# A change to a kernel

A Trainium2 kernel in raw Bass. Each change is traced through the code before it is run; then its result is given, and at the end why.

## The inputs

From the reference program:

~~~python
D_MODEL = 1024
BATCH = 1
SEQ = 2048
DEPTH = 2
DEC_BATCH = 8
DEC_SEQ = 1
PAST_LEN = 16384
PAGE_SIZE = 128
N_EVEN = (DEPTH + 1) // 2
N_ODD = DEPTH // 2
RMS_EPS = 1e-6
NORM_EPS = 1e-5
RET_HEADS = 4
RET_DK = D_MODEL // RET_HEADS // 2
RET_DV = D_MODEL // RET_HEADS
RET_QK_WIDTH = RET_HEADS * RET_DK
RET_V_WIDTH = RET_HEADS * RET_DV
RET_CHUNK = 128
ROPE_BASE = 10000.0
S5_GROUP = 16
S5_WIDTH = D_MODEL
S5_GROUPS = S5_WIDTH // S5_GROUP
S5_STATE = 64
S5_DT_MIN = 1e-3
S5_DT_MAX = 1e-1
HG_HEAD_DIM = 128
HG_WIDTH = D_MODEL
HG_HEADS = HG_WIDTH // HG_HEAD_DIM
HG_CHUNK = 64
MIX0_WIDTH = RET_V_WIDTH + S5_WIDTH
IN0_WIDTH = 2 * RET_QK_WIDTH + 2 * RET_V_WIDTH + 2 * S5_WIDTH
SPLIT0 = (RET_QK_WIDTH, 2 * RET_QK_WIDTH, 2 * RET_QK_WIDTH + RET_V_WIDTH,
          2 * RET_QK_WIDTH + 2 * RET_V_WIDTH, 2 * RET_QK_WIDTH + 2 * RET_V_WIDTH + S5_WIDTH)
IN1_WIDTH = 4 * HG_WIDTH
kernel_name = "retnet_s5_hgrn2_hybrid_step"
~~~

The reference program's inputs, by name, type and shape:

~~~text
x_prompt: float32 [1, 2048, 1024]
x_sample: float32 [8, 1, 1024]
state_ret: float32 [1, 8, 4, 128, 256]
state_s5_re: float32 [1, 8, 64, 64]
state_s5_im: float32 [1, 8, 64, 64]
state_hgrn: float32 [1, 8, 8, 128, 128]
norm_w: float32 [2, 1024]
final_norm_w: float32 [1024]
w_in0: float32 [1, 1024, 5120]
ret_gn_w: float32 [1, 1024]
s5_lam_re: float32 [1, 64, 64]
s5_lam_im: float32 [1, 64, 64]
s5_log_dt: float32 [1, 64]
s5_b_re: float32 [1, 64, 64, 16]
s5_b_im: float32 [1, 64, 64, 16]
s5_c_re: float32 [1, 64, 16, 64]
s5_c_im: float32 [1, 64, 16, 64]
s5_d: float32 [1, 1024]
s5_glu_w: float32 [1, 1024, 1024]
s5_glu_b: float32 [1, 1024]
w_out0: float32 [1, 2048, 1024]
w_in1: float32 [1, 1024, 4096]
hg_lower_bounds: float32 [2, 1024]
hg_norm_w: float32 [1, 1024]
w_out1: float32 [1, 1024, 1024]
~~~

## The kernel

This version passes the check below. Parts that the changes do not touch are left out, as marked.

~~~python
from contextlib import ExitStack, contextmanager
import concourse.bass as bass
from concourse import mybir
F32 = mybir.dt.float32
F32R = mybir.dt.float32r
ACT = mybir.ActivationFunctionType
ALU = mybir.AluOpType
P = 128
D = 1024
KD = D // P
T = 2048
NT = T // P
# ... lines 13 to 16 left out
CREDIT = 16
RMS_EPS, NORM_EPS = 1e-6, 1e-5
L8 = 8
NG = 64
NPAIR = NG // 2
GC = 16
NP = 64
HALF = T // 2
NTH = NT // 2
CHH = HALF // L8
UCH = NS + 1 + CHH + 1 + NS
YCH = UCH - NS - 1
XC = CHH + 1
COLS = (HALF + NS, HALF)
SHIFT = KD * (COLS[0] - COLS[1])
HBLOCKS = (((0, 344), (344, 344), (688, 344)), ((0, 512), (512, 512)))
# ... lines 33 to 39 stand in the diff
    shape[axis] = n
    return ap.broadcast_to(shape)
def pipelined(eng, front, back, count=NT):
# ... lines 43 to 51 left out
def semaphores(nc, tag):
    made = []
    def sem(name):
        made.append(nc.alloc_semaphore(name=f"{tag}_{name}"))
        return made[-1]
    yield sem
    nc.clear_and_free_semaphores(made)
    nc.all_engine_barrier()
SETUP_0 = 6
UP = 2
NU = NPAIR // UP
TURNED = ((5, 7, 9), (8,))
# ... lines 64 to 76 stand in the diff
    IN = NS + 1 + CHH
    STEPS = 17
    EV, BLKS = 4, 6
# ... lines 80 to 85 stand in the diff
        u_dram = scratch("u_s5", [2, KD, P // GC, L8, GC, UCH])
        kpad, kmat = scratch("kpad", [NG, GC, 2 * P]), scratch("kmat", [NG, P, P])
        wt_dram, g_dram = scratch("wt_s5", [NPAIR, P, 2, P]), scratch("g_s5", [NPAIR, P, 2, P])
        h_hi, h_lo = (by_half(sb(n, [P, KD, COLS[0]], F32R)) for n in ("h_hi", "h_lo"))
# ... lines 90 to 92 left out
        xt = [sb(f"xt{i}", [P, D]) for i in range(2)]
        xn = [sb(f"xn{i}", [P, D]) for i in range(2)]
        ident, wrow = sb("ident", [P, P]), sb("wrow", [P, D])
# ... lines 96 to 99 left out
        shared, held = sb("shared", [P, 9600]), [0]
        room = shared[:]
# ... lines 102 to 134 left out
        kt = [sb(f"kt{i}", [2 * GC, P]) for i in range(2)]
        h_last = sb("h_last", [P, 2, NPAIR])
        held[0] = 0
# ... lines 138 to 141 left out
        h_stack = in_x(UP, 2, YCH)
        y = [[in_x(2, YCH) for _ in range(UP)] for _ in range(2)]
        m_re, m_im, h_in, h_turned = (in_x(UP, 2, XC) for _ in range(4))
        ps = ctx.enter_context(nc.psum_tensor("p0_psum", [P, 8, BLK], F32))
        const_ld, s5_ld = sem("const_ld"), sem("s5_ld")
# ... lines 147 to 153 stand in the diff
             "w_lo_done", "blk_done", "ev_done", "zeroed", "waited"))
        slot_ld = [sem(f"slot_ld{i}") for i in range(2)]
# ... lines 156 to 161 stand in the diff
                              "wg_done", "w_done", "wt_mm", "wt_done", "k_mm", "k_done", "g_done", "x_mm",
                              "step_done", "hs_done", "y_mm", "y_done"))
        def tiles_of(hf):
# ... lines 165 to 169 left out
        def loads_of(no):
            return sum(slot_of(m) == slot_of(no) for m in range(no + 1))
        def tp_view(par, n):
# ... lines 173 to 182 stand in the diff
            def load_x(hf, t, tile, n):
                no = no_of(hf, t)
                last = max([m for m in range(no) if slot_of(m) == slot_of(no)], default=None)
                if last is not None:
                    sp.wait_ge(xn_done, last + 1)
                sp.dma_start(x_slots[slot_of(no)][0:n, :], x_in["x"][tile, :, :] if n == P else x_in["s"])\
                    .then_inc(x_ld[slot_of(no)], 16)
            load_x(0, *tiles_of(0)[0])
            sp.dma_start(wrow[:], a["norm_w"][0].unsqueeze(0).broadcast_to([P, D])).then_inc(const_ld, 16)
# ... lines 192 to 195 left out
            for par in range(2):
                sp.dma_start(w_raw[par][:], a["w_in0"][par]).then_inc(w_ld[par], 16)
# ... lines 198 to 220 left out
            def strips(hf, s0, n, job):
                def two(i):
                    for par in range(2):
# ... lines 224 to 243 left out
                        if job == "unit" and not (isinstance(i, int) and i == NU // 2 - 1):
                            sp.wait_ge(y_mm, i * 2 + (NU * hf + par + 3))
# ... lines 246 to 254 left out
            def kmats():
                sp.wait_ge(zero_st, 16)
                for e in range(2):
                    sp.wait_ge(k_st[e], 16 * (NPAIR // 2) + CREDIT)
                    sp.wait_ge(g_st[e], 16 * (NPAIR // 2) + CREDIT)
                    sp.wait_ge(wt_st[e], 16 * (NPAIR // 2) + CREDIT)
# ... lines 261 to 263 left out
            for s0, n, job in STRETCHES[0]:
                if job == "unit":
                    kmats()
                    for par in range(2):
                        sp.wait_ge(stored[par], stores_before(0, N_U + par))
                    sp.wait_ge(k_done, NPAIR + 2)
                    sp.wait_ge(kmat_st, 16 * L8)
                strips(0, s0, n, job)
            sp.wait_ge(hs_done, NU + 1)
            sp.dma_start(out_s, s_new[:]).then_inc(out_st, 16)
            for t in tiles_of(1):
                load_x(1, *t)
            for s0, n, job in STRETCHES[1]:
                if job == "unit":
# ... lines 278 to 288 stand in the diff
                with pool.Fori(0, N_P0 // 2) as i:
                    for par in range(2):
                        pool.wait_ge(w_ld[par], i * 16 + (16 * (N_P0 // 2) * hf + 16))
                        pool.wait_ge(blk_done, i * (6 - 2 * hf) + (blocks_before(hf, par) - (3, 2)[hf]))
                        pool.sem_inc(waited, 1)
                        pool.tensor_copy(w_hi[par][:], w_raw[par][:]).then_inc(w_hi_done, 1)
                        pool.wait_ge(w_hi_done, i * 2 + (N_P0 * hf + par + 1))
                        pool.tensor_tensor(w_lo[par][:], w_raw[par][:], w_hi[par][:].bitcast(F32),
                                           ALU.subtract).then_inc(w_lo_done, 1)
        @block.scalar
        def _(act):
            for par in range(2):
                act.sem_inc(stored[par], CREDIT)
                act.sem_inc(wt_st[par], CREDIT)
                act.sem_inc(y_st[par], CREDIT)
            act.sem_inc(ev_done, EV)
            act.sem_inc(wt_done, 2)
            act.sem_inc(y_done, 1)
# ... lines 307 to 316 left out
            def high(hf, t, tile, n):
                no, par = no_of(hf, t), no_of(hf, t) % 2
                act.wait_ge(tp_done, no + 1)
                if hf:
                    act.wait_ge(blk_done, blocks_before(0, N_P0 - 1) + min((t * P + n - 1 + SHIFT) // 344 + 1, 3))
                act.activation(h_hi[hf][:, :, t * P:t * P + n], tp_view(par, n), ACT.Copy).then_inc(hi_done, 1)
# ... lines 323 to 355 left out
            def strips(hf, s0, n, job):
                def two(i):
                    for par in range(2):
                        evict(hf, s0, i, par)
                        if job == "setup":
                            for e in range(2):
                                at = 2 * (s0 - SETUP_0) + 2 * par + e
                                act.wait_ge(wt_mm, i * 4 + (at + 1))
                                act.wait_ge(wt_st[e], i * 32 + (16 * (at // 2) + CREDIT))
# ... lines 365 to 368 left out
                        if job == "unit":
                            act.wait_ge(y_mm, i * 2 + (NU * hf + par + 3))
                            act.wait_ge(y_st[par], i * 64 + (64 * (NU // 2) * hf + CREDIT))
# ... lines 372 to 377 left out
            def unit_stores(half, i, par):
                at = i * 2 + (NU * half + par)
                act.wait_ge(y_done, at + 2)
                for jj in range(UP):
                    for c in range(2):
                        row = (2 * UP * par + 2 * jj + c) * GC
                        act.dma_start(y_dram[half, bass.ds(i * (4 * UP * GC) + row, GC), :, :]
                                     .rearrange("o t c -> t o c"), y[par][jj][:, c, :]).then_inc(y_st[par], 16)
# ... lines 386 to 395 left out
            for s0, n, job in STRETCHES[0]:
                strips(0, s0, n, job)
# ... lines 398 to 405 stand in the diff
                no, par = no_of(hf, t), no_of(hf, t) % 2
                dve.wait_ge(rms_done, no + 1)
# ... lines 408 to 412 left out
            def low(hf, t, tile, n):
                no, par = no_of(hf, t), no_of(hf, t) % 2
                dve.wait_ge(hi_done, no + 1)
                cols = slice(t * P, t * P + n)
                dve.tensor_tensor(h_lo[hf][:, :, cols], tp_view(par, n), h_hi[hf][:, :, cols].bitcast(F32),
                                  ALU.subtract).then_inc(lo_done, 1)
# ... lines 419 to 426 left out
            for par in range(2):
                dve.memset(out_flat[par], 0.0)
                dve.memset(w_apart[par][:], 0.0)
                dve.sem_inc(k_st[par], CREDIT)
                dve.sem_inc(g_st[par], CREDIT)
            dve.memset(zeros[:], 0.0).then_inc(zeroed, 1)
            dve.sem_inc(k_done, 2)
# ... lines 434 to 447 left out
            c1, c2 = 6.28125, 0.0019350051879882812
# ... lines 449 to 507 left out
            def further(k, jl, jn):
                shape = [P, jn, k]
# ... lines 510 to 578 left out
            def unit(half, i, par):
# ... lines 580 to 612 left out
                dve.wait_ge(y_mm, at + 2)
# ... lines 614 to 622 left out
                dve.tensor_copy(h_stack[:, :, :, XC:YCH], s_stack[:, pairs, :, :]).then_inc(hs_done, 1)
            def units(half):
                with dve.Fori(0, NU // 2) as i:
                    for par in range(2):
                        unit(half, i, par)
            for e in range(2):
                dve.wait_ge(wt_st[e], 16 * (NPAIR // 2) + CREDIT)
                dve.wait_ge(g_st[e], 16 * (NPAIR // 2) + CREDIT)
            dve.wait_ge(k_done, NPAIR + 2)
            link(dve.memset(h_in[:, :, :, 0], 0.0))
            dve.sem_inc(step_done, 1)
            dve.sem_inc(hs_done, 1)
# ... lines 635 to 640 stand in the diff
            pe.sem_inc(y_mm, 2)
            pe.sem_inc(k_mm, 2)
            pe.wait_ge(const_ld, 32)
            def prelude(hf):
                if hf:
                    pe.wait_ge(y_done, NU + 1)
# ... lines 647 to 654 left out
            def strip(hf, s0, i, par):
                pe.wait_ge(w_lo_done, i * 2 + (N_P0 * hf + s0 + par + 1))
                for b, (c0, n) in enumerate(HBLOCKS[hf]):
                    if s0 == 0 and par == 0:
                        pe.wait_ge(lo_done, min(no_of(hf, (c0 + n + P - 1) // P), no_of(hf, len(tiles_of(hf)))))
                    pe.wait_ge(ev_done, i * (6 - 2 * hf) + (blocks_before(hf, s0 + par) + b - BLKS + EV - 2))
# ... lines 661 to 666 left out
            def into(half, i, par):
                at = i * 2 + (NU * half + par)
                pe.wait_ge(slot_ld[par], i * 64 + (64 * (NU // 2) * half + 64))
                pe.wait_ge(hs_done, at + 1)
# ... lines 671 to 677 left out
            def out(half, i, par):
# ... lines 679 to 687 left out
                ins.then_inc(y_mm, 1)
            def strips(hf, s0, n, job):
                def two(i):
                    for par in range(2):
# ... lines 692 to 696 left out
                        if job == "setup":
                            for e in range(2):
# ... lines 699 to 706 left out
                                for c in range(2):
                                    ins = pe.matmul(ps[0:2 * GC, 6 + e, 0:P],
# ... lines 709 to 714 left out
            for s0, n, job in STRETCHES[0]:
                if job == "unit":
                    pe.wait_ge(wt_done, NPAIR + 2)
                    pe.wait_ge(k_done, NPAIR + 2)
                strips(0, s0, n, job)
# ... lines 720 to 731 stand in the diff
        def left(name, shape, dt=F32):
            return own_side.enter_context(nc.sbuf_tensor(f"rg_{name}", shape, dt))
        def right(name, shape, dt=F32):
            return strip_side.enter_context(nc.sbuf_tensor(f"rg_{name}", shape, dt, side="right"))
        staged, w_raw = left("staged", [P, 4, L8 * YCH]), left("w_raw", [P, 2, KD, P])
        zg, out = left("zg", [P, 2, COLS[0]]), left("out", [P, 2, COLS[0]])
        raw0, cross, o_nat = left("raw0", [P, 24, P]), left("cross", [P, 8, P]), left("o_nat", [P, RH, 2 * P])
        rot0, v_nat0, k_nat0 = left("rot0", [P, 8, P]), left("v_nat0", [P, RH, 2 * P]), left("k_nat0", [P, RH, P])
        state, gate0 = left("state", [P, RH, 2 * P]), left("gate0", [P, 8, P])
        rope0 = left("rope0", [P, 2, P])
        q_own, ident, eye8 = left("q_own", [P, RH, NS, NS]), left("ident", [P, P]), left("eye8", [P, NS, NS])
        gn_w, eps, bias = left("gn_w", [P, KD]), left("eps", [P, 1]), left("bias", [P, KD])
        stats0, mv0, std0, rstd0 = (left("stats0", [P, RH, 6]), left("mv0", [P, RH, 2]), left("std0", [P, RH]),
                                    left("rstd0", [P, RH]))
        h_hi, h_lo = (by_half(right(n, [P, KD, COLS[0]], F32R)) for n in ("h_hi", "h_lo"))
        w_hi0, w_lo0, w_hi1 = (right(n, [P, KD, P], F32R) for n in ("w_hi0", "w_lo0", "w_hi1"))
        raw1, rot1 = right("raw1", [P, 24, P]), right("rot1", [P, 8, P])
        w_lo1, v_nat1 = right("w_lo1", [P, KD, P], F32R), right("v_nat1", [P, RH, 2 * P])
        k_nat1, q_dec0, q_dec1, mask = (right(n, [P, RH, P]) for n in ("k_nat1", "q_dec0", "q_dec1", "mask"))
        q_decay, score, gate1 = right("q_decay", [P, RH, P]), right("score", [P, RH, P]), right("gate1", [P, 8, P])
        rope1 = right("rope1", [P, 2, P])
# ... lines 753 to 758 left out
        w_hi, w_lo = [w_hi0, w_hi1], [w_lo0, w_lo1]
        own_side.close()
        strip_side.close()
        def c_left(name, shape, dt=F32):
            return ctx.enter_context(nc.sbuf_tensor(f"c0_{name}", shape, dt))
        def c_right(name, shape, dt=F32):
            return ctx.enter_context(nc.sbuf_tensor(f"c0_{name}", shape, dt, side="right"))
# ... lines 766 to 779 left out
        def wo(part, k):
            top, low = (top_hi, low_hi) if part == 0 else (top_lo, low_lo)
# ... lines 782 to 796 left out
        c_const_ld = sem("c_const_ld")
        wo_ld, m_ld = [sem(f"wo_ld{i}") for i in range(len(slots))], [sem(f"m_ld{i}") for i in range(2)]
        x_ld, x_st, xn_st = ([sem(f"{n}{i}") for i in range(2)] for n in ("x_ld", "x_st", "xn_st"))
        wo_hi_done, wo_lo_done, m_hi_done, m_lo_done = (sem(n) for n in (
            "wo_hi_done", "wo_lo_done", "m_hi_done", "m_lo_done"))
        mm_done, sum_done, sq_done, rms_done, xr_done, xn_done, c_eps_set = (
            sem(n) for n in ("mm_done", "sum_done", "sq_done", "rms_done", "xr_done", "xn_done", "c_eps_set"))
        ident_ld, const_ld, bias_ld = sem("ident_ld"), sem("const_ld"), sem("bias_ld")
        ld, stored, w_ld, z_ld, g_stored = ([sem(f"{n}{i}") for i in range(2)] for n in (
            "ld", "stored", "w_ld", "z_ld", "g_stored"))
        y_ld = [sem(f"y_ld{i}") for i in range(4)]
        s_ld, s_stored, p_stored, s_read = [sem(f"s_ld{h}") for h in range(RH)], sem("s_stored"), sem("p_stored"), sem("s_read")
# ... lines 809 to 811 left out
        (cross_done, cos_done, rot_done, q_dec_done, vt_done, kt_done, v_done, k_done, sc_mm, sc_done, o_mm, st_mm,
         state_done, bn_done, mv_done, std_done, rstd_done, o_done, ot_done, silu_done, gate_done, mix_done, own_done,
         kv_mm, kv_done, kd_done) = (sem(n) for n in names)
        names = ("w_hi_done", "w_lo_done", "y_hi_done", "y_lo_done", "zs_done", "y_done", "pre_done", "blk_done",
                 "ev_done", "yg_done")
        (w_hi_done, w_lo_done, y_hi_done, y_lo_done, zs_done, y_done, pre_done, blk_done, ev_done, yg_done) = (
            sem(n) for n in names)
        N_CONST = 5
        LAST_A = KD - 1
        N_G = 2 * KD
        def half_of(g):
            return g // KD
# ... lines 824 to 830 stand in the diff
            return sum(32 if s < KD else 16 for s in range(g % 2, g, 2))
# ... lines 832 to 842 stand in the diff
                    body(i * 2 + par, i, par, P)
            body(NT, NT // 2, 0, NS)
        block = ctx.enter_context(nc.Block())
        @block.sync
        def _(sp):
# ... lines 848 to 855 left out
            def store(t):
                sp.wait_ge(mix_done, 2 * (t + 1))
                sp.dma_start(mix["z"][t, :, 0:8, :], gate[t % 2][:]).then_inc(stored[t % 2], 16)
            def load_row(hf, r):
                no = KD * hf + r
                if no >= 4:
                    sp.wait_ge(y_lo_done, no - 3)
                sp.dma_start(staged[:, r % 4, :], y_dram[hf, r * P:(r + 1) * P, :, :].rearrange("p t c -> p (t c)"))\
                    .then_inc(y_ld[r % 4], 16)
            def load_strip(g):
                if g >= 2:
                    sp.wait_ge(w_lo_done, g - 1)
                sp.dma_start(w_raw[:, g % 2], a["glu_w"][g % KD]).then_inc(w_ld[g % 2], 16)
            def load_gate(g):
                hf, s = half_of(g), 24 + g % KD
                if g >= 2:
                    sp.wait_ge(yg_done, block_no(g - 1, 0))
                sp.dma_start(zg[:, g % 2, 0:HALF].rearrange("p (t c) -> p t c", c=P),
                             z["z"][hf * NTH:(hf + 1) * NTH, :, s, :].rearrange("t p c -> p t c")).then_inc(z_ld[g % 2], 16)
                if hf == 0:
                    sp.dma_start(zg[:, g % 2, HALF:COLS[0]], z["zs"][:, s, :]).then_inc(z_ld[g % 2], 16)
            def store_strip(g):
                hf, s = half_of(g), KD + g % KD
                sp.wait_ge(yg_done, block_no(g + 1, 0))
                sp.dma_start(mix["z"][hf * NTH:(hf + 1) * NTH, :, s, :].rearrange("t p c -> p t c"),
                             out[:, g % 2, 0:HALF].rearrange("p (t c) -> p t c", c=P)).then_inc(g_stored[g % 2], 16)
                if hf == 0:
                    sp.dma_start(mix["zs"][:, s, :], out[:, g % 2, HALF:COLS[0]]).then_inc(g_stored[g % 2], 16)
            def load_row_out(k):
# ... lines 885 to 902 stand in the diff
                g = strip_of(k)
                if g == KD:
                    for r in range(4, KD):
                        load_row(1, r)
                if g >= 1:
                    store_strip(g - 1)
                    if g + 1 < N_G:
                        load_gate(g + 1)
                        load_strip(g + 1)
# ... lines 912 to 914 left out
                if k == NT:
                    sp.wait_ge(rot_done, NT)
                    sp.wait_ge(stored[0], 16)
                    for par in range(2):
                        sp.wait_ge(g_stored[par], store_count(KD + par))
                    sp.dma_start(m_raw[0][:], mix["z"][0, :, :, :]).then_inc(m_ld[0], 16)
                    sp.wait_ge(blk_done, block_no(N_G - 1, 0))
# ... lines 922 to 931 left out
                if g == KD:
                    sp.wait_ge(y_lo_done, 2 * KD)
                    for h in range(2):
                        sp.dma_start(s_state[h], a["ret_s0"][h]).then_inc(s_ld[h], 16)
            sp.wait_ge(w_lo_done, N_G)
            sp.dma_start(s_state[2], a["ret_s0"][2]).then_inc(s_ld[2], 16)
            sp.wait_ge(blk_done, block_no(N_G, 0))
# ... lines 939 to 974 left out
        def _(pool):
# ... lines 976 to 994 left out
            def gates(t, n):
                par = t % 2
                pool.wait_ge(silu_done, t + 1)
                if t >= 2:
                    pool.wait_ge(stored[par], 16 * (t // 2))
                pool.tensor_tensor(gate[par][:, :, 0:n], raw[par][:, 16:24, 0:n], bcast(gn_w[:], 2, n), ALU.mult)\
                    .then_inc(gate_done, 1)
            def split(g):
                par = g % 2
                pool.wait_ge(w_ld[par], 16 * (g // 2 + 1))
                if g >= 2:
                    pool.wait_ge(blk_done, block_no(g - 1, 0))
                pool.tensor_copy(w_hi[par][:], w_raw[:, par]).then_inc(w_hi_done, 1)
                pool.wait_ge(w_hi_done, g + 1)
                pool.tensor_tensor(w_lo[par][:], w_raw[:, par], w_hi[par][:].bitcast(F32), ALU.subtract)\
                    .then_inc(w_lo_done, 1)
# ... lines 1011 to 1017 stand in the diff
                    cosines(k, P)
                gates(k - 1, P)
                if g + 1 < N_G:
                    split(g + 1)
# ... lines 1022 to 1026 left out
            def tile(t, i, par, n):
                pool.wait_ge(m_hi_done, t + 1)
                pool.tensor_tensor(m_lo[par][:, :, 0:n], m_raw[par][:, :, 0:n],
                                   m_hi[par][:, :, 0:n].bitcast(F32), ALU.subtract).then_inc(m_lo_done, 1)
            tiles(pool, tile, 1)
        @block.scalar
        def _(act):
# ... lines 1034 to 1041 left out
            def strip_gate(g):
                v = zg[:, g % 2, 0:COLS[half_of(g)]]
                act.wait_ge(z_ld[g % 2], load_count(g))
                act.activation(v, v, ACT.Silu).then_inc(zs_done, 1)
            def sigmoid(g, b):
                c0, n = HBLOCKS[half_of(g)][b]
                act.wait_ge(blk_done, block_no(g, b) + 1)
                act.wait_ge(pre_done, g + 1)
                act.activation(out[:, g % 2, c0:c0 + n], ps[:, bank_of(g, b), 0:n], ACT.Sigmoid,
                               bias=bias[:, g % KD:g % KD + 1]).then_inc(ev_done, 1)
# ... lines 1052 to 1055 left out
            def high(hf, r):
                act.wait_ge(y_ld[r % 4], 16 * ((KD * hf + r) // 4 + 1))
                for c0, c1, l, s in row_views(hf, r):
                    ins = act.activation(h_hi[hf][:, r, c0:c1].rearrange("p (c t) -> p c t", t=l), s, ACT.Copy)
                    ins.then_inc(y_hi_done, 1)
            def high_row(k):
                if k == 0:
                    act.wait_ge(blk_done, block_no(N_G, 0))
                if k == EARLY:
                    act.wait_ge(mix_done, 2 * NT + 1)
                    act.wait_ge(s_stored, 16 * RH)
                act.wait_ge(wo_ld[slot_of(k)], 16 * slot_loads(k))
                act.activation(wo(0, k), slots[slot_of(k)], ACT.Copy).then_inc(wo_hi_done, 1)
# ... lines 1069 to 1082 stand in the diff
                    take_v(k, P)
                if g == KD:
                    for r in range(4, KD):
                        high(1, r)
                if g % KD:
                    sigmoid(g, 0)
                if k < NT:
# ... lines 1090 to 1109 stand in the diff
                    for r in range(4):
                        high(1, r)
            def store_own(h):
                act.wait_ge(kv_done, (h + 1) * (NS // 2))
                act.dma_start(out_s[h], s_state[h]).then_inc(s_stored, 16)
# ... lines 1115 to 1129 left out
            for par in range(2):
                act.sem_inc(x_st[par], CREDIT)
                act.sem_inc(xn_st[par], CREDIT)
# ... lines 1133 to 1136 left out
            def high(t, i, par, n=P):
                act.wait_ge(m_ld[par], i * 16 + 16)
                act.wait_ge(mm_done, t + 1)
                act.activation(m_hi[par][:, :, 0:n], m_raw[par][:, :, 0:n], ACT.Copy).then_inc(m_hi_done, 1)
# ... lines 1141 to 1170 left out
        def _(dve):
# ... lines 1172 to 1205 left out
            def low(hf, r):
                views = row_views(hf, r)
                dve.wait_ge(y_hi_done, 2 * min(KD * hf + r + 1, KD) + max(0, KD * hf + r + 1 - KD))
                for c0, c1, l, s in views:
                    ins = dve.tensor_tensor(h_lo[hf][:, r, c0:c1].rearrange("p (c t) -> p c t", t=l), s,
                                            h_hi[hf][:, r, c0:c1].bitcast(F32).rearrange("p (c t) -> p c t", t=l),
                                            ALU.subtract)
                ins.then_inc(y_lo_done, 1)
            def pre(g):
                hf, s, par = half_of(g), g % KD, g % 2
                n = COLS[hf]
                if g >= 2:
                    dve.wait_ge(g_stored[par], store_count(g))
                if s == 0:
                    dve.wait_ge(y_lo_done, KD * (hf + 1))
                dve.tensor_tensor(out[:, par, 0:n], h_hi[hf][:, s, 0:n].bitcast(F32), h_lo[hf][:, s, 0:n].bitcast(F32),
                                  ALU.add)\
                    .then_inc(y_done, 1)
                dve.wait_ge(y_done, g + 1)
                dve.wait_ge(zs_done, g + 1)
                dve.tensor_tensor(zg[:, par, 0:n], zg[:, par, 0:n], out[:, par, 0:n], ALU.mult).then_inc(pre_done, 1)
            def post(g, b):
                c0, n = HBLOCKS[half_of(g)][b]
                o = out[:, g % 2, c0:c0 + n]
                dve.wait_ge(pre_done, g + 1)
                dve.wait_ge(ev_done, block_no(g, b) + 1)
                dve.tensor_tensor(o, o, zg[:, g % 2, c0:c0 + n], ALU.mult).then_inc(yg_done, 1)
# ... lines 1233 to 1246 left out
            def low_row(k):
                dve.wait_ge(wo_hi_done, k + 1)
                dve.tensor_tensor(wo(1, k), slots[slot_of(k)], wo(0, k).bitcast(F32), ALU.subtract)\
                    .then_inc(wo_lo_done, 1)
            def low_tokens(par):
                dve.wait_ge(m_hi_done, par + 1)
                dve.tensor_tensor(m_lo[par][:], m_raw[par][:], m_hi[par][:].bitcast(F32), ALU.subtract)\
                    .then_inc(m_lo_done, 1)
# ... lines 1255 to 1268 stand in the diff
                    mask_scores(k - 1)
                if k >= 2:
                    mix_o(k - 2, 0)
# ... lines 1272 to 1280 stand in the diff
                    post(g, 0)
                if k == NT:
                    low_tokens(0)
                post(g, 1)
                if g == LAST_A:
# ... lines 1286 to 1369 left out
        def _(pe):
# ... lines 1371 to 1412 left out
            def products(g, b, r):
                c0, n = HBLOCKS[half_of(g)][b]
                par = g % 2
                for j, (w, h) in enumerate(((w_hi, h_hi), (w_hi, h_lo), (w_lo, h_hi))):
                    ins = pe.matmul(ps[:, bank_of(g, b), 0:n], w[par][:, r, :], h[half_of(g)][:, r, c0:c0 + n],
# ... lines 1418 to 1424 stand in the diff
                bank_free(g, b)
                for r in range(KD):
                    ins = products(g, b, r)
                ins.then_inc(blk_done, 1)
            def first_blocks(g):
                pe.wait_ge(w_lo_done, g + 1)
                for b in range(2):
                    bank_free(g, b)
                for r in range(KD):
                    pe.wait_ge(y_lo_done, KD * half_of(g) + r + 1)
                    for b in range(2):
# ... lines 1436 to 1441 stand in the diff
                g = strip_of(k)
                turn_k(k - 1, P)
# ... lines 1444 to 1453 stand in the diff
                    turn_v(k, P)
                if g % KD:
                    strip_block(g, 1)
                elif g:
                    first_blocks(g)
                if g == LAST_A:
                    strip_block(g, 2)
# ... lines 1461 to 1467 stand in the diff
                for k in ks:
                    pe.wait_ge(wo_lo_done, k + 1)
                    for par in pars:
                        if k == 0:
                            pe.wait_ge(m_lo_done, par + 3)
                            if par == 0:
                                pe.wait_ge(ev_done, block_no(N_G, 0))
# ... lines 1475 to 1484 left out
            pe.sem_inc(mm_done, 2)
# ... lines 1486 to 1505 left out
            behind = [((3,), (0,)), ((1,), (1,)), ((4,), (0,))]
# ... lines 1507 to 1541 left out
def project_hgrn(nc, a, x_in, z, mix, out_p, out_s, x_out):
    SUB = 32
# ... lines 1544 to 1550 left out
    with ExitStack() as ctx:
        def sb(name, shape, dt=F32):
            return ctx.enter_context(nc.sbuf_tensor(f"p1_{name}", shape, dt))
        def two(name, shape, dt=F32):
            return [sb(f"{name}{i}", shape, dt) for i in range(2)]
        sem = ctx.enter_context(semaphores(nc, "p1"))
        h_hi, h_lo = (by_half(sb(n, [P, KD, COLS[0]], F32R)) for n in ("h_hi", "h_lo"))
# ... lines 1558 to 1563 left out
        e_b, top, tot, rtot, low, one_less, less_one = (sb("e_b", [P, 2, KD]), sb("top", [P, KD]), sb("tot", [P, KD]),
# ... lines 1565 to 1590 left out
        w_ld, stored = ([sem(f"{n}{i}") for i in range(2)] for n in ("w_ld", "stored"))
# ... lines 1592 to 1595 left out
        m_ld, xi_ld, y_st = ([sem(f"{n}{i}") for i in range(2)] for n in ("m_ld", "xi_ld", "y_st"))
# ... lines 1597 to 1628 left out
        def half_of(g):
            return g // N_P1
# ... lines 1631 to 1799 left out
        def _(pool):
            def split(g):
                par = g % 2
                pool.wait_ge(w_ld[par], 16 * (g // 2 + 1))
                if g >= 2:
                    pool.wait_ge(blk_done, blocks_to(g - 1))
                pool.tensor_copy(w_hi[par][:], w_raw[par][:]).then_inc(w_hi_done, 1)
                pool.wait_ge(w_hi_done, g + 1)
                pool.tensor_tensor(w_lo[par][:], w_raw[par][:], w_hi[par][:].bitcast(F32), ALU.subtract)\
                    .then_inc(w_lo_done, 1)
# ... lines 1810 to 1879 left out
        def _(act):
            def high(hf, t, tile, n):
                no, par = no_of(hf, t), no_of(hf, t) % 2
                act.wait_ge(tp_done, no + 1)
                if hf:
                    act.wait_ge(blk_done, blocks_to(N_P1 - 1) + min((t * P + n - 1 + SHIFT) // 344 + 1, 3))
                act.activation(h_hi[hf][:, :, t * P:t * P + n], tp_view(hf, par, n), ACT.Copy).then_inc(hi_done, 1)
# ... lines 1887 to 1987 left out
        def _(dve):
# ... lines 1989 to 2027 left out
            def relative(n):
# ... lines 2029 to 2036 left out
                split = c[:].rearrange("p h (j s) -> p (h j) s", s=SUB)
# ... lines 2038 to 2154 left out
            def evict_last(b):
                c0, n = HBLOCKS[1][b]
# ... lines 2157 to 2212 left out
        def _(pe):
# ... lines 2214 to 2247 left out
            def last_strips(b):
                pe.wait_ge(w_lo_done, N_STRIPS)
                c0, n = HBLOCKS[1][b]
# ... lines 2251 to 2394 left out
                if k < N_HG:
                    turn_i(k)
# ... lines 2397 to 2402 stand in the diff
    m1 = {"z": scratch("m1", [NT, P, KD, P]), "zs": scratch("m1s", [P, KD, NS])}
    x1 = {"x": scratch("x1", [NT, P, D]), "s": scratch("x1s", [NS, D]),
# ... lines 2405 to 2412 stand in the diff
        "s5_p": (P, 2, NPAIR), "s5_s": (P, 2, NPAIR, NS),
        "hg_p": (P, HH, P), "hg_s": (HH, P, NS, P)}
def layout(i):
# ... lines 2416 to 2419 left out
    def pairs(v):
        v = v.reshape(NPAIR, 2, NP, *v.shape[2:])
        return np.moveaxis(v, 0, 2).reshape(P, NPAIR, *v.shape[3:])
# ... lines 2423 to 2464 left out
def kernel(**inputs):
# ... lines 2466 to 2478 left out
    s5_p = [unpair(r["s5_p"][:, c])[None, None] for c in range(2)]
    s5_s = [unpair(r["s5_s"][:, c]).transpose(2, 0, 1)[None] for c in range(2)]
# ... lines 2481 to 2484 left out
~~~

## The check

Each version is built for the chip and then run in the instruction-level simulator with its race detector on. The run must end, and the outputs must be finite and agree with the reference within bounds. A version can fail by a data race, a semaphore race, a deadlock, NaN or inf, wrong values, a read of memory that it has not written, or a refusal by the build. The simulator fills memory that was never written with NaN and refuses most reads of bytes that still belong to an earlier tile.

## Change 1, to the kernel above

~~~diff
--- before.py
+++ after.py
@@ -33,7 +33,9 @@
 N_U, N_P0 = KD, 40
 STRETCHES = (((0, 2, None), (2, 2, None), (4, 2, None), (6, 2, "setup"), (8, 14, "setup"), (22, 2, None),
               (24, 16, "unit")),
-             ((0, 2, None), (2, 6, None), (8, 2, None), (10, 16, "unit"), (26, 12, None), (38, 2, None)))
+             ((0, 2, None), (2, 6, None), (8, 2, None), (10, 16, "unit"), (26, 4, None), (30, 4, None), (34, 4, None),
+              (38, 2, None)))
+ROWS_AT = {"unit": (0, 1, 2), 26: (3, 4, 5), 30: (6, 7)}
 def bcast(ap, axis, n):
     ap = ap.unsqueeze(axis)
     shape = list(ap.shape)
@@ -64,13 +66,23 @@
 def by_half(buf):
     second = buf[:].rearrange("p k c -> p (k c)")[:, SHIFT:].rearrange("p (k c) -> p k c", c=COLS[1])
     return buf[:], second
+def row_parts(stage, hf):
+    stage = stage.rearrange("p (t c) -> p t c", c=YCH)
+    views = [(0, HALF, L8, stage[:, :, 0:CHH].rearrange("p t c -> p c t"))]
+    if hf == 0:
+        views.append((HALF, COLS[0], 1, stage[:, 0:1, CHH + 1:YCH].rearrange("p t c -> p c t")))
+    return views
 def rounds(eng, n, body):
     if n == 1:
         body(0)
     else:
         with eng.Fori(0, n) as i:
             body(i)
-def project_s5(nc, a, x_in, z, y_dram, out_p, out_s):
+def store_units(hf, s):
+    return 16 * (P // GC) if s < N_U else (32, 16)[hf]
+def stores_before(hf, s):
+    return CREDIT + sum(store_units(h, k) for h in range(2) for k in range(s % 2, N_P0, 2) if (h, k) < (hf, s))
+def project_s5(nc, a, x_in, z, y_dram, out_p, out_s, stored):
     PI = 3.141592653589793
     LP = L8 + 1
     N_S5 = 10
@@ -80,6 +92,12 @@
     with ExitStack() as ctx:
         def sb(name, shape, dt=F32):
             return ctx.enter_context(nc.sbuf_tensor(f"p0_{name}", shape, dt))
+        with ExitStack() as ahead:
+            def behind(name, shape, dt=F32R):
+                return ahead.enter_context(nc.sbuf_tensor(f"p0_next_{name}", shape, dt, side="right"))
+            behind("pad", [P, 24], F32)
+            y_hi, y_lo = (by_half(behind(n, [P, KD, COLS[0]]))[0] for n in ("h_hi", "h_lo"))
+            gw_hi, gw_lo = behind("w_hi0", [P, KD, P]), behind("w_lo0", [P, KD, P])
         sem = ctx.enter_context(semaphores(nc, "p0"))
         def scratch(name, shape):
             return nc.dram_tensor(name, shape, F32, kind="Internal").ap()
@@ -147,7 +165,6 @@
         x_ld, w_ld = [sem(f"x_ld{i}") for i in range(4)], [sem(f"w_ld{i}") for i in range(2)]
         x_slots = [xt[0][:], xt[1][:], turn_re[:].rearrange("p j c -> p (j c)")[:, 0:D],
                    turn_im[:].rearrange("p j c -> p (j c)")[:, 0:D]]
-        stored = [sem(f"stored{i}") for i in range(2)]
         (sq_done, rms_done, rstd_done, eps_set, xn_done, tp_done, hi_done, lo_done, w_hi_done, w_lo_done, blk_done,
          ev_done, zeroed, waited) = (sem(n) for n in (
              "sq_done", "rms_done", "rstd_done", "eps_set", "xn_done", "tp_done", "hi_done", "lo_done", "w_hi_done",
@@ -156,6 +173,11 @@
         wt_st, k_st, g_st = ([sem(f"{n}_st{i}") for i in range(2)] for n in ("wt", "k", "g"))
         y_st = [sem(f"y_st{i}") for i in range(2)]
         zero_st, kmat_st, out_st = sem("zero_st"), sem("kmat_st"), sem("out_st")
+        y_ld, gw_ld = [sem(f"y_ld{i}") for i in range(3)], sem("gw_ld")
+        y_hi_done, y_lo_done, gw_hi_done, gw_lo_done = (sem(n) for n in (
+            "y_hi_done", "y_lo_done", "gw_hi_done", "gw_lo_done"))
+        y_row = [room[:, e * L8 * YCH:(e + 1) * L8 * YCH] for e in range(3)]
+        gw_raw = room[:, 3 * L8 * YCH:3 * L8 * YCH + D].rearrange("p (k c) -> p k c", c=P)
         (chain, dt_done, mag_done, red_done, sin_done, setup_done, prod_done, wg_done, w_done, wt_mm, wt_done,
          k_mm, k_done, g_done, x_mm, step_done, hs_done, y_mm, y_done) = (
              sem(n) for n in ("chain", "dt_done", "mag_done", "red_done", "sin_done", "setup_done", "prod_done",
@@ -173,10 +195,6 @@
             return ps[:, 4 + 2 * par:6 + 2 * par, :].rearrange("p b (k c) -> p (b k) c", c=P)[:, :, 0:n]
         def blocks_before(hf, s):
             return (3 * s if hf == 0 else 3 * N_P0 + 2 * s) + BLKS
-        def store_units(hf, s):
-            return 16 * (P // GC) if s < N_U else (32, 16)[hf]
-        def stores_before(hf, s):
-            return CREDIT + sum(store_units(h, k) for h in range(2) for k in range(s % 2, N_P0, 2) if (h, k) < (hf, s))
         block = ctx.enter_context(nc.Block())
         @block.sync
         def _(sp):
@@ -278,11 +296,19 @@
                     for par in range(2):
                         sp.wait_ge(stored[par], stores_before(1, N_U + par))
                 strips(1, s0, n, job)
-            sp.wait_ge(hs_done, 2 * NU + 1)
-            sp.dma_start(out_p, h_last[:]).then_inc(out_st, 16)
+                if job == "unit":
+                    sp.wait_ge(hs_done, 2 * NU + 1)
+                    sp.dma_start(out_p, h_last[:]).then_inc(out_st, 16)
+                    sp.wait_ge(y_mm, 2 * NU + 2)
+                    for par in range(2):
+                        sp.wait_ge(y_st[par], 64 * NU + CREDIT)
+                    sp.dma_start(gw_raw, a["glu_w"][0]).then_inc(gw_ld, 16)
+                for r in ROWS_AT.get(job or s0, ()):
+                    if r >= 3:
+                        sp.wait_ge(y_lo_done, r - 2)
+                    sp.dma_start(y_row[r % 3], y_dram[0, r * P:(r + 1) * P, :, :].rearrange("p t c -> p (t c)"))\
+                        .then_inc(y_ld[r % 3], 16)
             sp.wait_ge(out_st, 32)
-            for par in range(2):
-                sp.wait_ge(y_st[par], 64 * NU + CREDIT)
         @block.gpsimd
         def _(pool):
             for hf in range(2):
@@ -398,8 +424,6 @@
             prelude(1)
             for s0, n, job in STRETCHES[1]:
                 strips(1, s0, n, job)
-            for par in range(2):
-                act.wait_ge(stored[par], stores_before(1, N_P0 - 2 + par) + 16)
         @block.vector
         def _(dve):
             def normalise(hf, t, tile, n):
@@ -635,6 +659,27 @@
             units(0)
             prelude(1)
             units(1)
+            def split_row(r):
+                dve.wait_ge(y_ld[r % 3], 16 * (r // 3 + 1))
+                for c0, c1, l, v in row_parts(y_row[r % 3], 0):
+                    ins = dve.tensor_copy(y_hi[:, r, c0:c1].rearrange("p (c t) -> p c t", t=l), v)
+                ins.then_inc(y_hi_done, 1)
+                dve.wait_ge(y_hi_done, r + 1)
+                for c0, c1, l, v in row_parts(y_row[r % 3], 0):
+                    ins = dve.tensor_tensor(y_lo[:, r, c0:c1].rearrange("p (c t) -> p c t", t=l), v,
+                                            y_hi[:, r, c0:c1].bitcast(F32).rearrange("p (c t) -> p c t", t=l),
+                                            ALU.subtract)
+                ins.then_inc(y_lo_done, 1)
+            dve.wait_ge(y_mm, 2 * NU + 2)
+            for par in range(2):
+                dve.wait_ge(y_st[par], 64 * NU + CREDIT)
+            dve.wait_ge(out_st, 32)
+            dve.wait_ge(gw_ld, 16)
+            dve.tensor_copy(gw_hi[:], gw_raw).then_inc(gw_hi_done, 1)
+            dve.wait_ge(gw_hi_done, 1)
+            dve.tensor_tensor(gw_lo[:], gw_raw, gw_hi[:].bitcast(F32), ALU.subtract).then_inc(gw_lo_done, 1)
+            for r in range(KD):
+                split_row(r)
         @block.tensor
         def _(pe):
             pe.sem_inc(blk_done, BLKS)
@@ -720,12 +765,11 @@
             prelude(1)
             for s0, n, job in STRETCHES[1]:
                 strips(1, s0, n, job)
-def retention_combine(nc, a, z, y_dram, mix, out_p, out_s, w_out, x_in, x_out, norm_w):
+def retention_combine(nc, a, z, y_dram, mix, out_p, out_s, w_out, x_in, x_out, norm_w, sem, z_stored):
     gammas = [1.0 - 2.0 ** (-5.0 - h) for h in range(RH)]
     NK = 16
     EARLY = KD
     with ExitStack() as ctx:
-        sem = ctx.enter_context(semaphores(nc, "rg"))
         ps = ctx.enter_context(nc.psum_tensor("rg_psum", [P, 8, BLK], F32))
         own_side, strip_side = ExitStack(), ExitStack()
         ctx.enter_context(nc.sbuf_tensor("rg_pad", [P, 24], F32, side="right"))
@@ -824,7 +868,7 @@
         def block_no(g, b):
             return 3 * min(g, KD) + 2 * max(0, g - KD) + b
         def bank_of(g, b):
-            return 6 + block_no(g, b) % 2
+            return 1 if block_no(g, b) == 2 else 6 + block_no(g, b) % 2
         def strip_of(k):
             return k - 1 if 0 <= k - 1 < N_G else None
         def store_count(g):
@@ -832,11 +876,7 @@
         def load_count(g):
             return store_count(g + 2)
         def row_views(hf, r):
-            stage = staged[:, r % 4, :].rearrange("p (t c) -> p t c", c=YCH)
-            views = [(0, HALF, L8, stage[:, :, 0:CHH].rearrange("p t c -> p c t"))]
-            if hf == 0:
-                views.append((HALF, COLS[0], 1, stage[:, 0:1, CHH + 1:YCH].rearrange("p t c -> p c t")))
-            return views
+            return row_parts(staged[:, r % 4, :], hf)
         def tiles(eng, body, first=0):
             with eng.Fori(first, NT // 2) as i:
                 for par in range(2):
@@ -885,18 +925,13 @@
                 sp.dma_start(slots[slot_of(k)], w_out[k * P:(k + 1) * P, :]).then_inc(wo_ld[slot_of(k)], 16)
             sp.dma_start(ident[:], a["ident"]).then_inc(ident_ld, 16)
             load(0)
-            load_strip(0)
-            load_row(0, 0)
-            load_row(0, 1)
+            for par in range(2):
+                sp.wait_ge(z_stored[par], stores_before(1, N_P0 - 2 + par) + 16)
             for d, s in ((q_decay, "q_decay"), (k_decay, "k_decay"), (mask, "ret_mask"), (gn_w, "gn_w"), (eye8, "eye8")):
                 sp.dma_start(d[:], a[s]).then_inc(const_ld, 16)
             sp.dma_start(bias[:], a["glu_b"]).then_inc(bias_ld, 16)
-            load_row(0, 2)
-            load_row(0, 3)
+            load_gate(0)
             load(1)
-            load_gate(0)
-            for r in range(4, KD):
-                load_row(0, r)
             load_strip(1)
             load_gate(1)
             for k in range(1, NT + 1):
@@ -1011,7 +1046,8 @@
             cosines(0, P)
             pool.wait_ge(const_ld, 16 * N_CONST)
             rotate(0, P)
-            split(0)
+            pool.sem_inc(w_hi_done, 1)
+            pool.sem_inc(w_ld[0], 16)
             for k in range(1, NT + 1):
                 g = strip_of(k)
                 if k < NT:
@@ -1069,14 +1105,16 @@
             def high_tokens(par):
                 act.wait_ge(m_ld[par], 16)
                 act.activation(m_hi[par][:], m_raw[par][:], ACT.Copy).then_inc(m_hi_done, 1)
-            for r in range(4):
-                high(0, r)
+            act.sem_inc(y_hi_done, 2 * KD)
+            for i in range(4):
+                act.sem_inc(y_ld[i], 32)
+            act.wait_ge(bias_ld, 16)
+            strip_gate(0)
+            sigmoid(0, 0)
+            sigmoid(0, 1)
             take_v(0, P)
             silu(0, P)
-            for r in range(4, KD):
-                high(0, r)
-            act.wait_ge(bias_ld, 16)
-            strip_gate(0)
+            sigmoid(0, 2)
             for k in range(1, NT + 1):
                 g = strip_of(k)
                 if k < NT:
@@ -1090,20 +1128,21 @@
                     silu(k, P)
                 if g + 1 < N_G:
                     strip_gate(g + 1)
-                if g % KD == 0:
+                if g == KD:
                     sigmoid(g, 0)
                 if k == NT:
                     act.wait_ge(gate_done, NT)
                     act.wait_ge(sc_mm, NT)
                     high_tokens(0)
-                sigmoid(g, 1)
+                if g:
+                    sigmoid(g, 1)
                 if k == NT:
                     high_row(0)
                     high_row(1)
                 if g == LAST_A:
                     sigmoid(g, 2)
                 deviation(k - 1, P)
-                if half_of(g) == 0 and g != LAST_A:
+                if g and half_of(g) == 0 and g != LAST_A:
                     sigmoid(g, 2)
                 if g == LAST_A:
                     act.wait_ge(blk_done, block_no(KD, 0))
@@ -1255,14 +1294,12 @@
             dve.sem_inc(m_lo_done, 2)
             dve.memset(eps[:], NORM_EPS)
             dve.memset(state[:], 0.0).then_inc(state_done, 1)
+            dve.sem_inc(y_lo_done, KD)
             turn(0, P)
-            for r in range(2):
-                low(0, r)
+            pre(0)
             dve.wait_ge(const_ld, 16 * N_CONST)
             decay_keys(0)
             mask_scores(0)
-            for r in range(2, KD):
-                low(0, r)
             for k in range(1, NT + 1):
                 g = strip_of(k)
                 if k >= 2:
@@ -1272,9 +1309,9 @@
                 if g == KD:
                     for r in range(4, KD):
                         low(1, r)
-                if g % KD == 0:
+                if g == KD:
                     pre(g)
-                else:
+                elif g:
                     post(g, 0)
                 turn(k, P if k < NT else NS)
                 if g % KD == 0:
@@ -1418,7 +1455,7 @@
                                     start=(r == 0 and j == 0), stop=(r == KD - 1 and j == 2))
                 return ins
             def bank_free(g, b):
-                if block_no(g, b) >= 2:
+                if block_no(g, b) >= 3:
                     pe.wait_ge(ev_done, block_no(g, b) - 1)
             def strip_block(g, b):
                 pe.wait_ge(w_lo_done, g + 1)
@@ -1436,6 +1473,10 @@
                         ins = products(g, b, r)
                         if r == KD - 1:
                             ins.then_inc(blk_done, 1)
+            pe.sem_inc(w_lo_done, 1)
+            pe.wait_ge(w_lo_done, 1)
+            first_blocks(0)
+            strip_block(0, 2)
             pe.wait_ge(ident_ld, 16)
             turn_v(0, P)
             for k in range(1, NT + 1):
@@ -1444,10 +1485,10 @@
                 if g % KD:
                     strip_block(g, 0)
                 scores(k - 1)
+                if k == 2:
+                    pe.wait_ge(ev_done, block_no(1, 0))
                 if k >= 2:
                     turn_o(k - 2, 0)
-                if k == 1:
-                    first_blocks(g)
                 if k < NT:
                     pe.wait_ge(v_done, k)
                     pe.wait_ge(state_done, k)
@@ -1461,7 +1502,7 @@
                 if k >= 2:
                     turn_o(k - 2, 1)
                 outputs(k - 1)
-                if half_of(g) == 0 and g != LAST_A:
+                if g and half_of(g) == 0 and g != LAST_A:
                     strip_block(g, 2)
                 new_states(k - 1)
             def rows(ks, pars):
@@ -2397,6 +2438,9 @@
 def program(nc, a, o):
     def scratch(name, shape):
         return nc.dram_tensor(name, shape, F32, kind="Internal").ap()
+    joint = ExitStack()
+    sem = joint.enter_context(semaphores(nc, "rg"))
+    z_stored = [sem(f"z_stored{i}") for i in range(2)]
     z0 = {"z": scratch("z0", [NT, P, 32, P]), "zs": scratch("z0s", [P, 32, NS])}
     z1 = {"z": scratch("z1", [NT, P, 32, P]), "zs": scratch("z1s", [P, 32, NS])}
     m0 = {"z": scratch("m0", [NT, P, 16, P]), "zs": scratch("m0s", [P, 16, NS])}
@@ -2405,8 +2449,10 @@
           "xn": scratch("x1n", [NT, P, D]), "xns": scratch("x1ns", [NS, D])}
     y5 = scratch("y5", [2, KD * P, L8, YCH])
     x0 = {"x": a["x_prompt"], "s": a["x_sample"]}
-    project_s5(nc, a, x0, z0, y5, o["s5_p"], o["s5_s"])
-    retention_combine(nc, a, z0, y5, m0, o["ret_p"], o["ret_s"], a["w_out0"], x0, x1, a["norm_w"][1])
+    project_s5(nc, a, x0, z0, y5, o["s5_p"], o["s5_s"], z_stored)
+    retention_combine(nc, a, z0, y5, m0, o["ret_p"], o["ret_s"], a["w_out0"], x0, x1, a["norm_w"][1],
+                      sem, z_stored)
+    joint.close()
     project_hgrn(nc, a, x1, z1, m1, o["hg_p"], o["hg_s"], {"x": o["y_p"], "s": o["y_s"]})
 OUTS = {"y_p": (NT, P, D), "y_s": (NS, D),
         "ret_p": (P, RH, 2 * P), "ret_s": (RH, P, NS, 2 * P),
~~~

### Trace

1. Inventory, in diff order.
- STRETCHES[1] cuts (26,12) into three stretches of 4. ROWS_AT is new. row_parts, store_units and stores_before become global.
- project_s5 takes `stored` from outside. A right-side stack `ahead` holds pad, h_hi, h_lo, w_hi0 and w_lo0, and is closed at once.
- New p0 semaphores are y_ld[3], gw_ld, y_hi/lo_done and gw_hi/lo_done. y_row and gw_raw are views of `room`.
- SP loads glu strip 0 and rows 0..7. ACT drops its final `stored` wait. DVE splits the strip and the rows.
- retention_combine uses an outer sem and z_stored. Block 2 moves to PSUM bank 1. bank_free starts at 3.
- SP waits z_stored and drops the half-0 loads. Pool, ACT, DVE and PE give credits and do strip 0 in the prologue.
- program opens and closes `joint`.

2. Do the two allocations give the same addresses? p0 right: pad [P,24] (96 B), h_hi, h_lo (8*1032*4 = 33024 B each), w_hi0, w_lo0 (4096 B each). rg right: `rg_pad` [P,24], h_hi, h_lo, then `w_hi0, w_lo0, w_hi1`. Order, sizes and side agree, and w_hi[0], w_lo[0] are w_hi0, w_lo0. The bytes that PE reads for g=0 are therefore those DVE wrote as gw_hi, gw_lo, y_hi and y_lo.

3. Do these 74336 B lie over live p0 tensors? The p0 left stack grows up over freed bytes. DVE writes only after `y_mm >= 2*NU+2`, both y_st full, and `out_st >= 32`, so the unit buffers, h_last and s_new are dead. Strips 26..39 still use h, w and the eviction buffers. h sits lowest; the lines that place w and out (90 to 92, 96 to 99) are left out, and the sum cannot be formed. `room` views: 3*1096 + 1024 = 4312 floats of 9600, in bounds; whether they stop short of w_lo0 is also not printed.

4. Are the views right? stage [P,8,137]; columns 0:128 become "p c t" [P,128,8] against y_hi[:, r, 0:1024] with t=8. Tail columns 129:137 with t=1 give [P,8,1] against 1024:1032. This is what row_views did. Tensor_copy to F32R on DVE in SBUF, then subtract with bitcast, is legal.

5. Row loop. SP after "unit": rows 0,1,2, no wait. At 26: r=3 waits y_lo_done 1, r=5 waits 3. At 30: r=6 waits 4, r=7 waits 5. Slot r%3 is freed by split_row(r-3), i.e. y_lo_done r-2. DVE waits 16*(r//3+1): 16, 32, 48. The reload of a slot is issued after DVE has passed the earlier count, so no partial DMA count can stand in for another. `job or s0` with s0=0 gives key 0, which is absent.

6. Can SP's new block in mid-stream deadlock? NPAIR=32, so NU=16 and 2*NU+2=34; credits 2 plus 32 units reach 34. y_st per parity: 16 units of 64 plus 16, which is 64*NU+CREDIT. ACT stores unit `at` in the same trip that waits y_mm `at+3`, so the last store belongs to the unit stretch. PE needs strips 26/27 at most; their load placement is left out, but in the peeled last trip SP skips the `y_mm` wait. DVE's tail needs nothing from the later strips but that SP gets past strips 26..29 and 30..33 to load rows 3..7. No cycle shows.

7. y_dram[0] is read after both y_st are full. Closed.

8. What covers the removed `stored` wait? Only strips 38 and 39 of half 1 can be in flight at the p0 exit. z_stored is not among the semaphores p0 clears. SP now waits the same count, `stores_before(1, N_P0-2+par)+16`. Before it run ident, load(0), and other engines' first work. load(0) reads z tile 0, strips 0:24, written in half 0; ACT's evictions in half 1 waited for those counts before the barrier.

9. Can early rg writes hit the eviction buffers still being read? Left side: staged 17536, w_raw to 25728, zg to 33984, out to 42240, raw0 to 54528, state 72960..77056, ident near 83712. p0's h fills 0..66048. With the three pairs of weights (24576 B) next, then `xt`, `xn`, `ident` and `wrow`, the eviction buffers start near 111,700, above the named rg left tensors and across v_nat1, w_lo1 and rot1. Those are written after load(1) or load_strip(1), which follow the z_stored wait. The true placement is left out; the moved wait fits this reading.

10. Strip 0 in rg. PE: w_lo_done 1 by its own sem_inc, y_lo_done r+1 from DVE's credit of 8 placed before turn(0). Blocks 0,1,2 go to banks 6,7,1. ACT strip_gate(0) needs z_ld from load_gate(0); DVE pre(0) gives pre_done 1; sigmoids give ev_done 1,2,3. At k=1 DVE does post(0,0..2), yg_done 3, which store_strip(0) waits for. No cycle.

11. Banks. Block 3 takes bank 7, last used by block 1, waits ev_done 2. Block 4 takes bank 6, waits 3. Block 5, bank 7, waits 4. Bank 1 is protected from turn_o by `pe.wait_ge(ev_done, block_no(1,0))` = 3 at k=2. Whether another k=1 user touches bank 1 is in left-out lines.

12. w_lo_done has two incrementers, PE and Pool. Can a wait be met by the wrong one? PE's wait 1 follows its own increment in its own stream. SP's load_strip(2) waits 1, but after store_strip(0) with yg_done 3, which descends from blk_done of PE after that increment. g=1 waits 2 and needs both. Pool's split(1) is unordered with PE's wait 1, yet cannot be needed for it. This is the least comfortable count.

13. Other credits. w_ld[0] gets 16 from Pool; split(2) waits 32, needing the DMA too. Pool w_hi_done credit 1, split(1) waits 2. ACT y_ld +32, high(1,0) waits 48; high(1,4) waits 64, after the load gated by y_lo_done 9. y_hi_done credit 16, low(1,0) waits 16+1. load_row(1,0..3) waits 5..8 pass on the credit, but staged has no earlier reader.

14. Loop guards. g runs 0..15 for k=1..16. g=0 skips pre, post(0,0) at the first place, sigmoids and blocks; g=8 does pre, sigmoid(8,0) and first_blocks(8); others unchanged. Counts of ev_done and blk_done keep block order.

15. Weighing. No fault follows from the printed lines. The open risks are the two-engine w_lo_done, bank 1 at k=1, and unseen placement in step 3. The riskiest new access is PE's read of the early-written h and w bytes, closed by the equal right-side stacks and the barrier at p0's exit. The forecast is that it passes.

Verdict before the run: it passes the check (chance of passing: 69 in 100).

### Result

The version read memory that it had not written, or went out of bounds.

~~~text
RuntimeError: Attempt to read data for sbuf tensor rg_w_hi0 (id: 94) accessed memory that's potentially conflicting with
  - p0_next_w_hi0 (line 97, 
~~~

## Trying a fix

The message, cut after "line 97", refuses a read through `rg_w_hi0` (id 94) because its bytes still belong to `p0_next_w_hi0`. Change 1 makes DVE write strip 0 through `gw_hi`, while `first_blocks(0)` reads the separately allocated `w_hi0`. Equal addresses, step 2's argument, do not make one tensor. The same slip affects `gw_lo`, `y_hi` and `y_lo`. Both functions must use one set of handles; the second must only reserve their space. Copying them again would lose the early split.

A second slip sits at step 12: PE's wait for `w_lo_done` 1 counts PE's increment, while Pool's `split(1)` increment is ordered after neither that increment nor that wait. Pool must give the credit, placed before `cosines(0, P)`, so that all increments come from one engine in order.

~~~diff
--- before.py
+++ after.py
@@ -83,5 +83,13 @@
 def stores_before(hf, s):
     return CREDIT + sum(store_units(h, k) for h in range(2) for k in range(s % 2, N_P0, 2) if (h, k) < (hf, s))
-def project_s5(nc, a, x_in, z, y_dram, out_p, out_s, stored):
+def early_tiles(nc):
+    with ExitStack() as ahead:
+        def behind(name, shape, dt=F32R):
+            return ahead.enter_context(nc.sbuf_tensor(f"p0_next_{name}", shape, dt, side="right"))
+        behind("pad", [P, 24], F32)
+        y_hi, y_lo = (by_half(behind(n, [P, KD, COLS[0]])) for n in ("h_hi", "h_lo"))
+        gw_hi, gw_lo = behind("w_hi0", [P, KD, P]), behind("w_lo0", [P, KD, P])
+    return y_hi, y_lo, gw_hi, gw_lo
+def project_s5(nc, a, x_in, z, y_dram, out_p, out_s, stored, early):
     PI = 3.141592653589793
     LP = L8 + 1
@@ -93,10 +101,5 @@
         def sb(name, shape, dt=F32):
             return ctx.enter_context(nc.sbuf_tensor(f"p0_{name}", shape, dt))
-        with ExitStack() as ahead:
-            def behind(name, shape, dt=F32R):
-                return ahead.enter_context(nc.sbuf_tensor(f"p0_next_{name}", shape, dt, side="right"))
-            behind("pad", [P, 24], F32)
-            y_hi, y_lo = (by_half(behind(n, [P, KD, COLS[0]]))[0] for n in ("h_hi", "h_lo"))
-            gw_hi, gw_lo = behind("w_hi0", [P, KD, P]), behind("w_lo0", [P, KD, P])
+        y_hi, y_lo, gw_hi, gw_lo = early[0][0], early[1][0], early[2], early[3]
         sem = ctx.enter_context(semaphores(nc, "p0"))
         def scratch(name, shape):
@@ -766,5 +769,5 @@
             for s0, n, job in STRETCHES[1]:
                 strips(1, s0, n, job)
-def retention_combine(nc, a, z, y_dram, mix, out_p, out_s, w_out, x_in, x_out, norm_w, sem, z_stored):
+def retention_combine(nc, a, z, y_dram, mix, out_p, out_s, w_out, x_in, x_out, norm_w, sem, z_stored, early):
     gammas = [1.0 - 2.0 ** (-5.0 - h) for h in range(RH)]
     NK = 16
@@ -788,6 +791,10 @@
         stats0, mv0, std0, rstd0 = (left("stats0", [P, RH, 6]), left("mv0", [P, RH, 2]), left("std0", [P, RH]),
                                     left("rstd0", [P, RH]))
-        h_hi, h_lo = (by_half(right(n, [P, KD, COLS[0]], F32R)) for n in ("h_hi", "h_lo"))
-        w_hi0, w_lo0, w_hi1 = (right(n, [P, KD, P], F32R) for n in ("w_hi0", "w_lo0", "w_hi1"))
+        for n in ("h_hi", "h_lo"):
+            right(n, [P, KD, COLS[0]], F32R)
+        for n in ("w_hi0", "w_lo0"):
+            right(n, [P, KD, P], F32R)
+        h_hi, h_lo, w_hi0, w_lo0 = early
+        w_hi1 = right("w_hi1", [P, KD, P], F32R)
         raw1, rot1 = right("raw1", [P, 24, P]), right("rot1", [P, 8, P])
         w_lo1, v_nat1 = right("w_lo1", [P, KD, P], F32R), right("v_nat1", [P, RH, 2 * P])
@@ -1044,4 +1051,5 @@
                 pool.tensor_tensor(w_lo[par][:], w_raw[:, par], w_hi[par][:].bitcast(F32), ALU.subtract)\
                     .then_inc(w_lo_done, 1)
+            pool.sem_inc(w_lo_done, 1)
             cosines(0, P)
             pool.wait_ge(const_ld, 16 * N_CONST)
@@ -1474,6 +1482,4 @@
                         if r == KD - 1:
                             ins.then_inc(blk_done, 1)
-            pe.sem_inc(w_lo_done, 1)
-            pe.wait_ge(w_lo_done, 1)
             first_blocks(0)
             strip_block(0, 2)
@@ -2442,4 +2448,5 @@
     sem = joint.enter_context(semaphores(nc, "rg"))
     z_stored = [sem(f"z_stored{i}") for i in range(2)]
+    early = early_tiles(nc)
     z0 = {"z": scratch("z0", [NT, P, 32, P]), "zs": scratch("z0s", [P, 32, NS])}
     z1 = {"z": scratch("z1", [NT, P, 32, P]), "zs": scratch("z1s", [P, 32, NS])}
@@ -2450,7 +2457,7 @@
     y5 = scratch("y5", [2, KD * P, L8, YCH])
     x0 = {"x": a["x_prompt"], "s": a["x_sample"]}
-    project_s5(nc, a, x0, z0, y5, o["s5_p"], o["s5_s"], z_stored)
+    project_s5(nc, a, x0, z0, y5, o["s5_p"], o["s5_s"], z_stored, early)
     retention_combine(nc, a, z0, y5, m0, o["ret_p"], o["ret_s"], a["w_out0"], x0, x1, a["norm_w"][1],
-                      sem, z_stored)
+                      sem, z_stored, early)
     joint.close()
     project_hgrn(nc, a, x1, z1, m1, o["hg_p"], o["hg_s"], {"x": o["y_p"], "s": o["y_s"]})
~~~

Strip 0's weights and rows are now written and read through the same tensors, and the reservations keep the other addresses and the space total unchanged. Pool alone increments `w_lo_done`: the credit makes 1 and `split(1)` makes 2, so every later count stands. The risk is a fault the refusal hid: bank 1 at k=1, or the eviction buffers after the moved `stored` wait, whose placement is left out. Passing is more likely than not. Chance of passing: 72 in 100.

The patched version passed the check.

The pass confirms the ownership fault. The shared handles leave strip 0's addresses and data flow as they were, so that part only quiets the check. The `w_lo_done` hunk was not tested alone, and no run reported a race there. The second slip named above is not one. Before `split(1)`, Pool runs `gates(0, P)`, which waits for `silu_done` 1. ACT runs `silu(0, P)` after `sigmoid(0, 1)`, which waits for `blk_done` 2, and PE gives that after its wait for `w_lo_done` 1. The body of `silu` is left out; if it gives `silu_done` once per tile, as the counts imply, Pool's increment was already ordered after PE's wait. The hunk was then not needed, and it only makes `first_blocks(0)` wait for Pool's credit. The patched version was not run on a chip.

## Why change 1 failed

The deciding rule is the check's own: most reads of bytes that still belong to an earlier tile are refused, and this one was. Before the change, strip 0 was written and read through the second phase's own tensors: Pool's `split(0)` filled the weights, ACT's `high(0, r)` and DVE's `low(0, r)` the rows. The credits replace their counts, not their writes.

Only the checker objects: a chip would likely read the bytes DVE wrote (not run).

The trace in hindsight. Step 2 went wrong. It found that order, sizes and side agree and concluded "The bytes that PE reads for g=0 are therefore those DVE wrote". That settles the address and leaves the owner open. The name was never compared: `nc.sbuf_tensor(f"p0_next_{name}", ...)` on the write, `f"rg_{name}"` on the read. The check's text states the refusal, and the printed prologue has no write to any `rg_` copy of strip 0 before `first_blocks(0)`. Those two facts gave the result before the run.

Step 15 repeated the error by closing the riskiest access with "equal right-side stacks and the barrier at p0's exit". A barrier orders the accesses; it does not transfer ownership.

The recounted numbers hold: 74336 bytes for the stack with its pad, 4312 floats of `room`, 34 for `y_mm`, and the credits of step 13. The open risks of steps 3 and 11 are also in the patched version, and neither failed there in the simulator. Step 12's two incrementers are gone from it, so its pass says nothing about them. For that count PE's wait for 1 is met by PE's own increment, which comes before it in PE's own stream. Step 12 called Pool's `split(1)` and PE's wait unordered, which is a second false step: the chain through `gates(0, P)`, `silu(0, P)` and `sigmoid(0, 1)` orders Pool's increment after PE's wait.

To carry over. When data is handed from one phase to the next in SBUF, check that the first read uses the same tensor handle as the write; for most reads, equal addresses under a new allocation do not satisfy this simulator.
